# A change to a kernel

A Trainium2 kernel in Tile. Each change is traced through the code before it is run; then its result is given, and at the end why.

## The inputs

From the reference program:

~~~python
D_MODEL = 1024
BATCH = 1
SEQ = 1024
DEPTH = 1
D_MIX = 2 * D_MODEL
D_SSD = D_MIX // 2
SSD_HEAD_DIM = 64
SSD_HEADS = D_SSD // SSD_HEAD_DIM
SSD_GROUPS = 4
SSD_STATE = 128
SSD_CONV = 4
SSD_CHUNK = 128
D_POOL = D_MIX - D_SSD
POOL_WINDOWS = (2, 4, 8, 16)
POOL_GROUPS = len(POOL_WINDOWS)
POOL_GROUP_DIM = D_POOL // POOL_GROUPS
D_XBC = D_SSD + 2 * SSD_GROUPS * SSD_STATE
D_IN_PROJ = D_SSD + D_XBC + SSD_HEADS + D_POOL
D_FF = 2816
N_MOD = 9
FFN_RES = 0.5
EPS = 1e-6
kernel_name = "hybrid_ssd_pool_macaron_adaln"
_drawn_inputs = setup_inputs
def setup_inputs(seed: int = 0) -> dict:
    key = jax.random.key(seed)
    ks = jax.random.split(key, 32)
    f32 = jnp.float32
    def normal(k, shape, scale):
        return jax.random.normal(k, shape, f32) * scale
    dt0 = jnp.exp(jax.random.uniform(ks[9], (DEPTH, SSD_HEADS), f32,
                                     minval=np.log(1e-3), maxval=np.log(1e-1)))
    return {
        "x": normal(ks[0], (BATCH, SEQ, D_MODEL), 1.0),
        "c": normal(ks[1], (BATCH, D_MODEL), 1.0),
        "w_ada": normal(ks[2], (DEPTH, D_MODEL, N_MOD * D_MODEL), 0.5 * D_MODEL ** -0.5),
        "b_ada": normal(ks[3], (DEPTH, N_MOD * D_MODEL), 0.02),
        "ffn1_norm": 1.0 + normal(ks[4], (DEPTH, D_MODEL), 0.02),
        "ffn1_w_gate": normal(ks[5], (DEPTH, D_MODEL, D_FF), D_MODEL ** -0.5),
        "ffn1_w_up": normal(ks[6], (DEPTH, D_MODEL, D_FF), D_MODEL ** -0.5),
        "ffn1_w_down": normal(ks[7], (DEPTH, D_FF, D_MODEL), D_FF ** -0.5),
        "mix_norm": 1.0 + normal(ks[8], (DEPTH, D_MODEL), 0.02),
        "w_in": normal(ks[10], (DEPTH, D_MODEL, D_IN_PROJ), D_MODEL ** -0.5),
        "conv_w": normal(ks[11], (DEPTH, SSD_CONV, D_XBC), SSD_CONV ** -0.5),
        "conv_b": normal(ks[12], (DEPTH, D_XBC), 0.02),
        "dt_bias": dt0 + jnp.log(-jnp.expm1(-dt0)),
        "a_log": jnp.log(jax.random.uniform(ks[13], (DEPTH, SSD_HEADS), f32, minval=1.0, maxval=16.0)),
        "d_skip": 1.0 + normal(ks[14], (DEPTH, SSD_HEADS), 0.02),
        "ssd_norm_w": 1.0 + normal(ks[15], (DEPTH, D_SSD), 0.02),
        "pool_w": normal(ks[16], (DEPTH, POOL_GROUPS, POOL_GROUP_DIM, POOL_GROUP_DIM), POOL_GROUP_DIM ** -0.5),
        "pool_b": normal(ks[17], (DEPTH, POOL_GROUPS, POOL_GROUP_DIM), 0.02),
        "pool_scale": 1.0 + normal(ks[18], (DEPTH, D_POOL), 0.02),
        "w_out": normal(ks[19], (DEPTH, D_MIX, D_MODEL), D_MIX ** -0.5),
        "ffn2_norm": 1.0 + normal(ks[20], (DEPTH, D_MODEL), 0.02),
        "ffn2_w_gate": normal(ks[21], (DEPTH, D_MODEL, D_FF), D_MODEL ** -0.5),
        "ffn2_w_up": normal(ks[22], (DEPTH, D_MODEL, D_FF), D_MODEL ** -0.5),
        "ffn2_w_down": normal(ks[23], (DEPTH, D_FF, D_MODEL), D_FF ** -0.5),
        "final_norm": 1.0 + normal(ks[24], (D_MODEL,), 0.02),
    }
def setup_inputs(seed=0):
    import zlib
    import numpy as np
    out = dict(_drawn_inputs(seed))
    spreads = {}
    factors = {'ffn1_norm': 8.0,
     'mix_norm': 24.372,
     'conv_b': 200.0,
     'd_skip': 200.0,
     'ssd_norm_w': 200.0,
     'pool_b': 43.673,
     'pool_scale': 24.459,
     'ffn2_norm': 34.675,
     'final_norm': 22.601,
     'a_log': 3.176}
    for name, (base, spread) in spreads.items():
        noise = np.random.default_rng([zlib.crc32(name.encode()), seed]).standard_normal(out[name].shape)
        drawn = base * np.exp(spread * noise) if base else spread * noise
        out[name] = __import__('jax').numpy.asarray(drawn.astype(out[name].dtype))
    for name, factor in factors.items():
        out[name] = (out[name] * factor).astype(out[name].dtype)
    return out
~~~

## The kernel

This version passes the check below. Parts that the changes do not touch are left out, as marked.

~~~python
from contextlib import ExitStack
import concourse.bass as bass
import concourse.tile as tile
from concourse import mybir
from concourse._compat import with_exitstack
F32 = mybir.dt.float32
F32R = mybir.dt.float32r
AF = mybir.ActivationFunctionType
ALU = mybir.AluOpType
PSUM = bass.MemoryType.PSUM
DRAM = bass.MemoryType.DRAM
P = 128
D = 1024
T = 1024
HT = 512
KD = D // P
KH = KD // 2
DFF = 2816
NF = DFF // P
NQ = NF // 2
G = 4
NCH = HT // P
EPS = 1e-6
V_BADA = 0
V_N1 = 72
V_NM = 80
V_N2 = 88
V_NF = 96
V_CW = 104
V_CB = 168
V_DSK = 184
V_SNW = 192
V_PB = 200
V_PS = 208
V_ALOG = 216
V_DTB = 280
NV = 281
@with_exitstack
def hybrid_layer(ctx: ExitStack, tc: tile.TileContext, xT, c_bc, wada, vecs, cst,
                 gu1, dn1, win, wdt, poolw, wout, gu2, dn2, outT):
    nc = tc.nc
    sb = ctx.enter_context(tc.tile_pool(name="sb", bufs=1, side="left"))
    ps = ctx.enter_context(tc.tile_pool(name="ps", bufs=8, space=PSUM))
    dr = ctx.enter_context(tc.tile_pool(name="dr", bufs=2, space=DRAM))
    def bank():
        return ps.tile([P, HT], F32, name="pb", tag="pb")
    cur = {}
    def open_pool(key, name, side):
        cm = tc.tile_pool(name=name, bufs=1, side=side, reuse_waits="tile")
        cur[key] = cm.__enter__()
        cur[key + "!"] = cm
    def close_pool(key):
        cur.pop(key + "!").__exit__(None, None, None)
        del cur[key]
    def t2(nm):
        pool, bufs = cur["t2"]
        return pool.tile([P, HT], F32, name=nm, tag="t2", bufs=bufs)
    def pair(nm):
        return cur["hid"].tile([P, 2, HT], F32R, name=nm, tag="hid", bufs=8)
    open_pool("ffn", "ffn1", "left")
    cur["t2"] = (cur["ffn"], 9)
    vec = sb.tile([P, NV], F32, name="vec")
    cbc = cur["ffn"].tile([P, D], F32, name="cbc", tag="cbc", bufs=1)
    crow = sb.tile([1, D], F32, name="crow", tag="raw", bufs=4)
    nc.sync.dma_start(out=crow, in_=c_bc)
    xt = [[None, None] for _ in range(KD)]
    def load_x(hf):
        for d in range(KD):
            t = sb.tile([P, HT], F32, name=f"x{d}_{hf}")
            nc.sync.dma_start(out=t, in_=xT[d, :, hf * HT:(hf + 1) * HT])
            xt[d][hf] = t
    load_x(0)
    nc.sync.dma_start(out=vec, in_=vecs)
    ones = sb.tile([P, P], F32, name="ones")
    nc.vector.memset(ones, 1.0)
    epsc = sb.tile([P, 1], F32, name="epsc")
    nc.vector.memset(epsc, EPS)
    def warm_ln():
        t = sb.tile([P, 1], F32, name="warm", tag="warm", bufs=2)
        i = nc.scalar.activation(out=t, in_=epsc, func=AF.Sqrt)
        tc.keep_in_program_order(i)
    def tt(out, a, b, op):
        nc.vector.tensor_tensor(out=out, in0=a, in1=b, op=op)
    def split(dst, src):
        nc.scalar.copy(out=dst[:, 0, :], in_=src)
        nc.vector.tensor_tensor(out=dst[:, 1, :], in0=src, in1=dst[:, 0, :].bitcast(F32), op=ALU.subtract)
    def full(t, n):
        return t[:, n, :].bitcast(F32)
    KINDS = {"w": 6, "tw": 8, "wo": 4, "w0": 14}
    stream = []
    state = {"emitted": 0, "limit": 1 << 30}
    class Blk:
        def __init__(self, make, kind):
            self.make, self.kind = make, kind
            self.src = self.w = None
        def load(self):
            if self.src is None:
                self.src = self.make()
        def prep(self):
            self.load()
            k = self.kind
            if k == "w0":
                self.w = cur["ffnB"].tile([P, 2, HT], F32R, name="w0", tag="hb", bufs=20)
            else:
                pool = {"tw": "ph2", "wo": "hid"}.get(k)
                pool = sb if pool is None else cur[pool]
                self.w = pool.tile([P, 2, HT], F32R, name=k, tag=k, bufs=KINDS[k])
            nc.scalar.copy(out=self.w[:, 0, :], in_=self.src)
            nc.vector.tensor_tensor(out=self.w[:, 1, :], in0=self.src, in1=self.w[:, 0, :].bitcast(F32),
                                    op=ALU.subtract)
            self.src = None
    def queue(make, kind="w"):
        b = Blk(make, kind)
        b.idx = len(stream)
        stream.append(b)
        return b
    def use(b, base=None):
        base = (b if base is None else base).idx
        live = {k: 0 for k in KINDS}
        for x in stream[base:state["emitted"]]:
            live[x.kind] += 1
        while state["emitted"] < min(len(stream), state["limit"]):
            x = stream[state["emitted"]]
            if live[x.kind] >= KINDS[x.kind]:
                break
            x.prep()
            live[x.kind] += 1
            state["emitted"] += 1
        return b.w
    def raw_tile():
        return sb.tile([P, D], F32, name="wraw", tag="raw", bufs=4)
    def half_src(src, h):
        def make():
            t = sb.tile([P, HT], F32, name="wraw", tag="raw", bufs=4)
            nc.sync.dma_start(out=t, in_=src[:, h * HT:(h + 1) * HT])
            return t
        return make
    class Unit:
        def __init__(self, src):
            got = {}
            def raw(h):
                if not got:
                    got["t"] = raw_tile()
                    nc.sync.dma_start(out=got["t"], in_=src)
                return got["t"][:, h * HT:(h + 1) * HT]
            self.b = [queue(lambda h=h: raw(h)) for h in range(2)]
    def mmw(out, w, col, m, act, start, stop, c=slice(0, HT)):
        whi = w[:, 0, col:col + m]
        wlo = w[:, 1, col:col + m]
        nc.tensor.matmul(out=out, lhsT=whi, rhs=act[:, 0, c], start=start, stop=False, skip_group_check=True)
        nc.tensor.matmul(out=out, lhsT=whi, rhs=act[:, 1, c], start=False, stop=False, skip_group_check=True)
        nc.tensor.matmul(out=out, lhsT=wlo, rhs=act[:, 0, c], start=False, stop=stop, skip_group_check=True)
    def mm3(out, u, col, m, act, start, stop):
        b = u[col // HT]
        mmw(out, b.w, col % HT, m, act, start, stop)
    plan = {}
    def add(key, src):
        plan[key] = Unit(src)
    def unit(u):
        use(u.b[0])
        return u.b
    class Combo:
        def __init__(self, src0, src1, early):
            self.src, self.early = (src0, src1), early
            self.raw = [None, None]
            self.s = {}
            self.blk = {}
        def part(self, i, h):
            if self.raw[i] is None:
                self.raw[i] = raw_tile()
                nc.sync.dma_start(out=self.raw[i], in_=self.src[i])
            return self.raw[i][:, h * HT:(h + 1) * HT]
        def make(self, n):
            if n in "12":
                if self.early:
                    return half_src(self.src[0], int(n) - 1)()
                return self.part(0, int(n) - 1)
            if not self.s:
                a11, a12, a21, a22 = (self.part(i, h) for i in range(2) for h in range(2))
                s = self.s = {k: cur["ffn"].tile([P, HT], F32, name="ws", tag="ws", bufs=4) for k in "5673"}
                tt(s["5"], a21, a22, ALU.add)
                tt(s["6"], s["5"], a11, ALU.subtract)
                tt(s["7"], a11, a21, ALU.subtract)
                tt(s["3"], a12, s["6"], ALU.subtract)
            return self.part(1, 1) if n == "4" else self.s[n]
        def plan(self, n, kind="w"):
            self.blk[n] = queue(lambda: self.make(n), kind)
            return self.blk[n]
    M_ORDER = "3254176"
    M_A = {"1": ("11", "22", 1), "2": ("21", "22", 1), "3": ("11",), "4": ("22",), "5": ("11", "12", 1),
           "6": ("21", "11", -1), "7": ("12", "22", -1)}
    class FFN:
        def __init__(self, nm, gu, dn, gate, pairs, group, ahead):
            self.nm, self.gu, self.dn, self.gate = nm, gu, dn, gate
            self.pairs, self.group = pairs, group
            cs = self.combos = [Combo(gu[m, 2 * q], gu[m, 2 * q + 1], 2 * (q - pairs) + m < ahead)
                                for q in range(pairs, NQ) for m in range(2)]
            self.first = len(stream)
            self.blk = {}
            with_c0 = self.with_c0 = "12" if len(group) < 6 else "1"
            for h in range(2):
                for t in group:
                    self.plan_tile(t, 0, h, "w0")
                if len(with_c0) > h:
                    cs[0].plan("12"[h], "w0")
            rest = [(q, m, i) for q in range(pairs) for m in range(2) for i in range(2)]
            a = [(q, m, i) for q, m, i in rest if q == 0]
            self.steps = [(0, p) for p in "12" if p not in with_c0]
            self.steps += [("tile", t, 0) for t in rest if t not in group]
            self.steps += [(i, p) for i in range(1, ahead) for p in "12"]
            self.steps += [("group", a, 1)] + [("tile", t, 1) for t in rest if t not in a]
            for i in range(len(cs)):
                self.steps += [(i, p) for p in ("65734" if i < ahead else "1265734")]
            for s in self.steps:
                if s[0] == "tile":
                    for h in range(2):
                        self.plan_tile(s[1], s[2], h)
                elif s[0] == "group":
                    for h in range(2):
                        for t in s[1]:
# ... lines 221 to 230 left out
            self.spill = {}
        def plan_tile(self, t, hf, h, kind="w"):
            q, m, i = t
            self.blk[t, hf, h] = queue(half_src(self.gu[m, 2 * q + i], h), kind)
        def landing(self, M, nm, bufs):
            if M == "3":
                return sb.tile([P, HT], F32, name=nm, tag="raw", bufs=4)
            return cur["ph2"].tile([P, HT], F32, name=nm, tag=nm, bufs=bufs)
        def make_w(self, M, q):
            ts = []
            for a in M_A[M][:2]:
                t = self.landing(M, "dw", 6)
                r, h = int(a[0]) - 1, int(a[1]) - 1
                nc.sync.dma_start(out=t, in_=self.dn[2 * q + h, :, r * HT:(r + 1) * HT])
                ts.append(t)
            if len(ts) == 2:
                tt(ts[0], ts[0], ts[1], ALU.add if M_A[M][2] == 1 else ALU.subtract)
            return ts[0]
        def make_t(self, M, q):
            t = self.landing(M, "dth", 4)
            nc.sync.dma_start(out=t, in_=self.spill[M, q])
            return t
        def halloc(self, first=False):
            if first:
                return cur["ffn"].tile([P, 2, HT], F32R, name="h", tag="h", bufs=8)
            return cur["ffnB"].tile([P, 2, HT], F32R, name="h", tag="hb", bufs=20)
        def first_half(self, d, t):
            self.b["1" if d < KH else "2", d % KH] = x = self.halloc(True)
            split(x, t)
        def second_half(self, d, t):
            k = d % KH
            x = self.halloc()
            split(x, t)
            if d < KH:
                self.b12[k] = x
                return
            self.b["3", k] = x
            t11, t12, t21 = xt[k][0], xt[k][1], xt[d][0]
            tt(t11, t12, t11, ALU.subtract)
            tt(t12, t, t12, ALU.subtract)
            tt(t, t, t11, ALU.subtract)
            tt(t21, t21, t, ALU.subtract)
            for n, s in (("6", t), ("5", t11), ("7", t12)):
                self.b[n, k] = y = self.halloc()
                split(y, s)
        def fourth(self, k):
            self.b["4", k] = y = self.halloc()
            split(y, xt[k + KH][0])
        def start(self):
            self.b, self.b12, self.hid, self.sil = {}, {}, {}, {}
            self.xs = {}
        def save_x(self, d, hf):
            t = self.xs[d, hf] = dr.tile([P, HT], F32, name=f"xs{d}_{hf}", bufs=1)
            nc.sync.dma_start(out=t, in_=xt[d][hf])
        def reload_x(self, n):
            d, hf = n // 2, n % 2
            nc.sync.dma_start(out=xt[d][hf], in_=self.xs[d, hf] if self.xs else xT[d, :, hf * HT:(hf + 1) * HT])
        def act(self, hf, d):
            if hf == 0:
                return self.b["1" if d < KH else "2", d % KH]
            return self.b12[d] if d < KH else self.b["3", d - KH]
        def run_group(self, ts, hf, side, c=None):
            bs = [bank() for _ in ts]
            for d in range(KD):
                h, k = d // KH, d % KH
                base = self.blk[ts[0], hf, h]
                for b, t in zip(bs, ts):
                    mmw(b, use(self.blk[t, hf, h], base), k * P, P, self.act(hf, d), d == 0, d == KD - 1)
                p = "12"[h]
                if c is not None and p in self.with_c0:
                    if k == 0:
                        o = bank()
                        if h:
                            c.alpha = o
                        else:
                            c.beta = o
                    mmw(o, use(c.blk[p], base), k * P, P, self.act(hf, d), k == 0, k == KH - 1)
                    if k == KH - 1:
                        self.after(0, c, p)
                side(d)
            for b, t in zip(bs, ts):
                self.put_plain(t, hf, b)
        def run_tile(self, t, hf):
            b = bank()
            for d in range(KD):
                mmw(b, use(self.blk[t, hf, d // KH]), (d % KH) * P, P, self.act(hf, d), d == 0, d == KD - 1)
            self.put_plain(t, hf, b)
        def put_plain(self, t, hf, b):
            q, m, i = t
            if m == 0:
                s = self.sil[q, i, hf] = t2("s")
                nc.scalar.activation(out=s, in_=b, func=AF.Silu)
                return
            s = self.hid[q, i, hf] = self.sil.pop((q, i, hf))
            tt(s, s, b, ALU.mult)
            if hf == 1 and i == 1:
                self.spill_pair(q)
        def store(self, M, q, t):
            d = self.spill[M, q] = dr.tile([P, HT], F32, name=f"sp{self.nm}_{M}_{q}", bufs=1)
            nc.sync.dma_start(out=d, in_=t)
        def spill_pair(self, q):
            b11, b12, b21, b22 = (self.hid.pop((q, i, hf)) for i in range(2) for hf in range(2))
            self.store("2", q, b11)
            self.store("5", q, b22)
            for n, (M, x, y, op, o) in enumerate((("6", b11, b12, ALU.add, None), ("3", b12, b22, ALU.subtract, b12),
                                                  ("7", b21, b22, ALU.add, None), ("4", b21, b11, ALU.subtract, b21),
                                                  ("1", b11, b22, ALU.add, None))):
                if o is None:
                    if q < self.pairs:
                        o = t2("sp")
                    else:
                        j = (q % 2) * 3 + n // 2
                        o = xt[j // 2][j % 2]
                tt(o, x, y, op)
                self.store(M, q, o)
        def phase1(self, side):
            cs = self.combos
            state["limit"] = self.second
            self.run_group(self.group, 0, lambda d: side("p0", d), cs[0])
            for n, s in enumerate(self.steps):
                if s[0] == "tile":
                    self.run_tile(s[1], s[2])
                    continue
                if s[0] == "group":
                    self.run_group(s[1], s[2], lambda d: side("p1", d))
                    continue
                i, p = s
                c = cs[i]
                if p == "1":
                    c.beta = bank()
                    dst = c.beta
                elif p == "2":
                    dst = c.alpha = bank()
                elif p == "5":
                    dst = c.gamma = bank()
                else:
                    dst = c.gamma if p == "3" else c.beta
                w = use(c.blk[p])
                for k in range(KH):
                    mmw(dst, w, k * P, P, self.b[p, k], p in "125" and k == 0, k == KH - 1)
                self.after(i, c, p)
                side("c", n)
                if 60 <= n < 80 and n % 2 == 0:
                    self.reload_x(6 + (n - 60) // 2)
            for n in range(6):
                self.reload_x(n)
        def put(self, i, r, hf, src, psum):
            q = self.pairs + i // 2
            if i % 2 == 0:
                s = t2("s") if psum else src
                nc.scalar.activation(out=s, in_=src, func=AF.Silu)
                self.sil[q, r, hf] = s
            else:
                s = self.sil.pop((q, r, hf))
                tt(s, s, src, ALU.mult)
                self.hid[q, r, hf] = s
        def after(self, i, c, p):
            if p == "1":
                c.u1 = t2("u1")
                nc.scalar.copy(out=c.u1, in_=c.beta)
            elif p == "2":
                tt(c.u1, c.u1, c.alpha, ALU.add)
                self.put(i, 0, 0, c.u1, False)
            elif p == "6":
                c.u2 = t2("u2")
                nc.scalar.copy(out=c.u2, in_=c.beta)
            elif p == "5":
                c.g = t2("g5")
                nc.scalar.copy(out=c.g, in_=c.gamma)
            elif p == "7":
                u3 = t2("u3")
                nc.scalar.copy(out=u3, in_=c.beta)
                tt(u3, u3, c.g, ALU.add)
                self.put(i, 1, 1, u3, False)
            elif p == "3":
                tt(c.u2, c.u2, c.gamma, ALU.add)
                self.put(i, 0, 1, c.u2, False)
            elif p == "4":
                self.put(i, 1, 0, c.beta, True)
                if i % 2 == 1:
                    self.spill_pair(self.pairs + i // 2)
        def phase2(self, last, between, parts=None):
            g = [mods[self.gate * KD + d] for d in range(KD)]
            def upd(d, hf, src):
                nc.vector.scalar_tensor_tensor(out=xt[d][hf], in0=src, scalar=g[d], in1=xt[d][hf],
                                               op0=ALU.mult, op1=ALU.add)
            w = [cur["ph2"].tile([P, HT], F32, name="acw", tag="acw", bufs=4) for _ in range(4)]
            r = [cur["ph2"].tile([P, HT], F32, name="acr", tag="acr", bufs=4) for _ in range(4)]
# ... lines 419 to 471 left out
    def mix_order(g):
        return [8 + 2 * g, 9 + 2 * g, 16 + g, 20 + g, 2 * g, 2 * g + 1]
    def add_out(hf, k0):
        plan[hf, "out", k0] = [[queue(half_src(wout[k], h), "w" if h or (hf == 1 and k0 >= 8) else "wo")
                                 for k in range(k0, k0 + 4)] for h in range(2)]
    def plan_mix(hf):
# ... lines 478 to 490 left out
        add_out(hf, 12)
    ffn1 = FFN("1", gu1, dn1, 2, 2, [(0, 0, 0), (0, 0, 1), (0, 1, 0), (0, 1, 1), (1, 0, 0), (1, 0, 1)], 2)
    plan_mix(0)
    plan_mix(1)
    ffn2 = FFN("2", gu2, dn2, 8, 1, [(0, 0, 0), (0, 0, 1), (0, 1, 0), (0, 1, 1)], 4)
    mods = {}
    def ada_raw(j, big=False):
        if big:
            raw = cur["ffnB"].tile([P, 2, HT], F32R, name="araw", tag="hb", bufs=20)
            raw = raw.rearrange("p a b -> p (a b)").bitcast(F32)
        else:
            raw = sb.tile([P, D], F32, name="araw", tag="raw", bufs=4)
        nc.sync.dma_start(out=raw, in_=wada[j])
        return raw
    def ada(j, raw):
        acc = sb.tile([P, 1], F32, name=f"mod{j}")
        nc.vector.scalar_tensor_tensor(out=raw, in0=raw, scalar=1.0, in1=cbc, op0=ALU.mult,
                                       op1=ALU.mult, accum_out=acc)
        m = j // KD
        k = j % KD
        e = nc.gpsimd
        b = vec[:, V_BADA + j:V_BADA + j + 1]
        if m in (1, 4, 7):
            nw = {1: V_N1, 4: V_NM, 7: V_N2}[m] + k
            e.tensor_scalar(out=acc, in0=acc, scalar1=b, scalar2=1.0, op0=ALU.add, op1=ALU.add)
            e.tensor_tensor(out=acc, in0=acc, in1=vec[:, nw:nw + 1], op=ALU.mult)
        elif m in (2, 8):
            e.tensor_scalar(out=acc, in0=acc, scalar1=b, scalar2=0.5, op0=ALU.add, op1=ALU.mult)
        else:
            e.tensor_tensor(out=acc, in0=acc, in1=b, op=ALU.add)
        mods[j] = acc
    def rstd(psb, inv_n, n=HT):
        v = t2("rv")[:, :n]
        y = sb.tile([P, HT], F32, name="ry", tag="nrm", bufs=2)[:, :n]
        nc.scalar.activation(out=y, in_=psb, func=AF.Sqrt, scale=inv_n, bias=epsc)
        nc.vector.tensor_scalar(out=v, in0=psb, scalar1=inv_n, scalar2=EPS, op0=ALU.mult, op1=ALU.add)
        nc.vector.reciprocal(out=y, in_=y)
        nc.vector.scalar_tensor_tensor(out=v, in0=v, scalar=-0.5, in1=y, op0=ALU.mult, op1=ALU.mult)
        nc.vector.tensor_tensor(out=v, in0=v, in1=y, op=ALU.mult)
        nc.vector.scalar_tensor_tensor(out=y, in0=v, scalar=1.5, in1=y, op0=ALU.add, op1=ALU.mult)
        return y
    class Stat:
        def __init__(self, inv_n):
            self.acc = None
            self.inv_n = inv_n
            self.y = None
        def add_pair(self, i, n, ts, side=None):
            if i == 0:
                self.bank = bank()
            qs = [t2("sq"), t2("sq")]
            for q, t in zip(qs, ts):
                nc.scalar.activation(out=q, in_=t, func=AF.Square)
            if i + 2 < n:
                nc.vector.tensor_tensor(out=qs[1], in0=qs[0], in1=qs[1], op=ALU.add)
                qs = qs[1:]
            if side is not None:
                side(i // 2)
            for q in qs:
                nc.tensor.matmul(out=self.bank, lhsT=ones, rhs=q, start=i == 0, stop=i + 2 == n and q is qs[-1])
            self.last = qs[-1]
        def add_pairs(self, ts, cb2):
            def side(j):
                if j < 2:
                    nc.vector.tensor_copy(out=cbc[:, j * HT:(j + 1) * HT], in_=cb2[j])
            for i in range(0, len(ts), 2):
                self.add_pair(i, len(ts), ts[i:i + 2], side)
        def fin_pairs(self):
            self.y = rstd(self.bank, self.inv_n)
        def add_part(self, ts, c):
            b = bank()
            nc.tensor.matmul(out=b[:, c], lhsT=ones, rhs=self.acc[:, c], start=True, stop=False)
            for i, t in enumerate(ts):
                q = t2("sq")
                nc.scalar.activation(out=q[:, c], in_=t[:, c], func=AF.Square)
                nc.tensor.matmul(out=b[:, c], lhsT=ones, rhs=q[:, c], start=False, stop=i == len(ts) - 1)
            n = c.stop - c.start
            with tc.high_priority(200):
                return rstd(b[:, c], self.inv_n, n)
        def add(self, t):
            q = t2("sq")
            nc.scalar.activation(out=q, in_=t, func=AF.Square)
            if self.acc is not None:
                nc.vector.tensor_tensor(out=q, in0=q, in1=self.acc, op=ALU.add)
            self.acc = q
        def finish(self):
            b = bank()
            nc.tensor.matmul(out=b, lhsT=ones, rhs=self.acc, start=True, stop=True)
            with tc.high_priority(200):
                self.y = rstd(b, self.inv_n)
    class Norm:
        def __init__(self, hf, sub, put=None):
            self.hf, self.sub, self.put = hf, sub, put
            self.stat = Stat(1.0 / D)
            self.h = [None] * KD
        def sq(self, d):
            self.stat.add(xt[d][self.hf])
        def fin(self):
            self.stat.finish()
        def mk(self, d):
            t = t2("xn")
            nc.vector.tensor_tensor(out=t, in0=xt[d][self.hf], in1=self.stat.y, op=ALU.mult)
            o = t if self.put is None else xt[d][self.hf]
            nc.scalar.activation(out=o, in_=t, func=AF.Identity, scale=mods[(3 * self.sub + 1) * KD + d],
                                 bias=mods[3 * self.sub * KD + d])
            if self.put is not None:
                self.put(d, o)
                return
            self.h[d] = cur["mixA"].tile([P, 2, HT], F32R, name="h", tag="hm", bufs=8)
            split(self.h[d], t)
    class Ride:
        def __init__(self):
            self.now = 0
            self.q = {}
        def at(self, when, fn):
            assert when >= self.now
            self.q.setdefault(when, []).append(fn)
        def tick(self):
            for fn in self.q.pop(self.now, []):
                fn()
            self.now += 1
    ride = Ride()
    def down(tiles, us, gate, hf, after=None, tick=False):
        n = len(tiles)
        for d in range(KD):
            b = bank()
            for i in range(n):
                mmw(b, use(us[d // KH][i], us[d // KH][0]), (d % KH) * P, P, tiles[i], i == 0, i == n - 1)
            nc.vector.scalar_tensor_tensor(out=xt[d][hf], in0=b, scalar=mods[gate * KD + d], in1=xt[d][hf],
                                           op0=ALU.mult, op1=ALU.add)
            if after is not None:
                after(d)
            if tick and d % 2 == 1:
                ride.tick()
    n1 = [Norm(0, 0, ffn1.first_half), Norm(1, 0, ffn1.second_half)]
    raws = {}
    open_pool("ffnB", "ffn1b", "right")
    def ada_pair(k):
        for j in (8 + k, k):
            raws[j] = ada_raw(j, True)
    ffn1.start()
    with tc.manual_schedule(engines={mybir.EngineType.Activation, mybir.EngineType.DVE}):
        nc.scalar.activation(out=crow, in_=crow, func=AF.Silu)
        cb2 = [bank(), bank()]
        for j in range(2):
            nc.tensor.matmul(out=cb2[j], lhsT=ones[:1, :], rhs=crow[:, j * HT:(j + 1) * HT], start=True, stop=True)
        ada_pair(0)
        n1[0].stat.add_pairs([xt[d][0] for d in range(KD)], cb2)
        warm_ln()
        for b in stream[:3]:
            b.load()
        ada_pair(1)
        for j in (8, 0):
            ada(j, raws[j])
        q = n1[0].stat.last
        idle = bank()
        for _ in range(6):
            nc.tensor.matmul(out=idle, lhsT=ones, rhs=q, start=True, stop=True)
        n1[0].stat.fin_pairs()
        n1[0].mk(0)
        for b in stream[:7]:
            b.prep()
        state["emitted"] = 7
    for k in range(1, KD):
        if k + 1 < KD:
            ada_pair(k + 1)
        for j in (8 + k, k):
            ada(j, raws[j])
        n1[0].mk(k)
        for b in stream[state["emitted"]:min(14, state["emitted"] + 2)]:
            b.prep()
            state["emitted"] += 1
        if k == 3:
            load_x(1)
    ada_next = [16]
    def prep_dt():
        for i, t in enumerate((tri, trs, ident)):
            nc.sync.dma_start(out=t, in_=cst[:, i * P:(i + 1) * P])
        nc.sync.dma_start(out=icnt, in_=cst[:, 3 * P:3 * P + 16])
        tc.keep_in_program_order(nc.scalar.activation(out=aexp, in_=vec[:, V_ALOG:V_ALOG + 64], func=AF.Exp))
        dtraw = sb.tile([P, KD, 16], F32, name="dtraw", tag="raw", bufs=4)
        nc.sync.dma_start(out=dtraw.rearrange("p k m -> p (k m)"), in_=wdt)
        nc.scalar.copy(out=dtw[:, :, :16], in_=dtraw)
        nc.vector.tensor_tensor(out=dtw[:, :, 16:], in0=dtraw, in1=dtw[:, :, :16].bitcast(F32), op=ALU.subtract)
    def side1(where, k):
        if where == "p0":
            if 2 <= k <= 5:
                with tc.high_priority(150):
                    i = 2 * k - 4
                    n1[1].stat.add_pair(i, KD, [xt[i][1], xt[i + 1][1]])
                    if k == 5:
                        n1[1].stat.fin_pairs()
            elif k == 7:
                for d in range(KD):
                    n1[1].mk(d)
                for d in range(KH):
                    ffn1.fourth(d)
        elif where == "c" and k >= 14:
            if ada_next[0] < 72 and k % 2 == 0:
                ada(ada_next[0], ada_raw(ada_next[0]))
                ada_next[0] += 1
    def between1(n, q):
        if (n, q) == (3, 0):
            prep_dt()
        elif (n, q) == (6, 4):
            nm[0].fin()
            for k in range(KD):
                nm[0].mk(k)
    nm = [Norm(0, 1), Norm(1, 1)]
    def last1(hf, d):
        if hf == 0:
            nm[0].sq(d)
    ffn1.phase1(side1)
    close_pool("ffn")
    close_pool("ffnB")
    open_pool("mixA", "mixA", "left")
    mA = cur["mixA"]
    tri = mA.tile([P, P], F32, name="tri")
    trs = mA.tile([P, P], F32, name="trs")
    ident = mA.tile([P, P], F32, name="ident")
    icnt = mA.tile([P, 16], F32, name="icnt")
    aexp = mA.tile([P, 64], F32, name="aexp")
    dtw = mA.tile([P, KD, 32], F32R, name="dtw")
    open_pool("ph2", "ph2", "right")
    cur["t2"] = (mA, 8)
    ffn1.phase2(last1, between1)
    close_pool("ph2")
    open_pool("hid", "hidp", "right")
    open_pool("mix", "mix", "left")
    mp = cur["mix"]
    halo = sb.tile([P, 16, 3], F32, name="halo")
    uhalo = sb.tile([P, KD, 15], F32, name="uhalo")
    spers = mp.tile([P, G, 2 * P], F32, name="spers")
    def small(nm):
        return mp.tile([P, 64], F32, name=nm, tag="s64", bufs=8)
    def proj(hf, m, h):
        u = unit(plan[(hf, "in", m)])
        b = bank()
        for k in range(KD):
            mm3(b, u, k * P, P, h[k], k == 0, k == KD - 1)
        return b
    def dt_stages(h, res):
        S = {}
        def mm():
            b = bank()
            for k in range(KD):
                nc.tensor.matmul(out=b[:32, :], lhsT=dtw[:, k, :], rhs=h[k][:, 0, :], start=k == 0, stop=False)
                nc.tensor.matmul(out=b[:16, :], lhsT=dtw[:, k, :16], rhs=h[k][:, 1, :], start=False,
                                 stop=k == KD - 1)
            dtc = t2("dtc")
            nc.scalar.activation(out=dtc[:32, :], in_=b[:32, :], func=AF.Identity,
                                 bias=vec[:32, V_DTB:V_DTB + 1])
            S["dtc"] = dtc
        def softplus():
# ... lines 744 to 764 left out
            dt = mp.tile([P, 64], F32, name="dt", tag="dt", bufs=2)
# ... lines 766 to 769 left out
        def cums():
            b2 = bank()
            nc.tensor.matmul(out=b2[:, 0:64], lhsT=tri, rhs=S["adt"], start=True, stop=True)
            nc.tensor.matmul(out=b2[:, 64:128], lhsT=trs, rhs=S["adt"], start=True, stop=True)
            acs = mp.tile([P, 64], F32, name="acs", tag="acs", bufs=2)
            dds = mp.tile([P, 64], F32, name="dds", tag="dds", bufs=2)
            nc.vector.tensor_copy(out=acs, in_=b2[:, 0:64])
            nc.scalar.activation(out=dds, in_=b2[:, 64:128], func=AF.Exp)
            nc.vector.tensor_tensor(out=dds, in0=dds, in1=res["dt"], op=ALU.mult)
            res["acs"], res["dds"] = acs, dds
        def spill():
            b3 = bank()
            nc.tensor.transpose(out=b3[:64, :P], in_=res["acs"], identity=ident)
            acsT = mp.tile([64, P], F32, name="acsT", tag="acsT", bufs=1)
            nc.vector.tensor_copy(out=acsT, in_=b3[:64, :P])
            scr = dr.tile([64, P], F32, name="scr")
            nc.sync.dma_start(out=scr, in_=acsT)
            res["scr"] = scr
        return mm, softplus, cums, spill
    def g2(nm):
        return mp.tile([P, HT], F32, name=nm, tag="g2", bufs=10)
# ... lines 791 to 803 left out
    class SSD:
        def __init__(self, hf, g, tl, dtp, outs):
            self.hf, self.g, self.tl, self.dtp, self.outs = hf, g, tl, dtp, outs
        def load(self):
            g, scr = self.g, self.dtp["scr"]
            self.dec = mp.tile([P, 16, P], F32, name="dec", tag="dec", bufs=1)
            nc.sync.dma_start(out=self.dec.rearrange("p a b -> p (a b)"),
                              in_=scr[g * 16:(g + 1) * 16, :].rearrange("a b -> (a b)")
                              .rearrange("(o n) -> o n", o=1).broadcast_to([P, 16 * P]))
            self.sd = []
            v = scr[g * 16:(g + 1) * 16, :].rearrange("(c r) l -> r c l", r=4)
            for j in range(2):
                t = mp.tile([P, NCH, P], F32, name="sd", tag="sd", bufs=2)
                for r in range(2):
                    nc.sync.dma_start(out=t[r * 64:(r + 1) * 64],
                                      in_=v[2 * j + r:2 * j + r + 1].broadcast_to([64, NCH, P]))
                self.sd.append(t)
        def tr(self):
            g, tl = self.g, self.tl
            self.xdt = cur["hid"].tile([P, NCH, 2 * P], F32, name="xdt", tag="hid", bufs=8)
            self.xds = cur["hid"].tile([P, NCH, 2 * P], F32, name="xds", tag="hid", bufs=8)
# ... lines 825 to 842 left out
        def decay(self):
            dec, g, acs = self.dec, self.g, self.dtp["acs"]
            self.cd = small("cd")
            nc.scalar.activation(out=self.cd[:, :16], in_=dec[:, :, P - 1], func=AF.Exp)
            for j in range(2):
                nc.scalar.activation(out=self.sd[j], in_=self.sd[j], func=AF.Exp)
            for a in range(16):
                nc.scalar.activation(out=dec[:, a, :], in_=dec[:, a, :], func=AF.Relu, scale=-1.0,
                                     bias=acs[:, g * 16 + a:g * 16 + a + 1])
            nc.scalar.activation(out=dec, in_=dec, func=AF.Exp, scale=-1.0)
        def cb(self):
            bT, cT = self.tl[2:4]
            b = bank()
            for c in range(NCH):
                s = slice(c * P, (c + 1) * P)
                nc.tensor.matmul(out=b[:, s], lhsT=bT[:, s], rhs=cT[:, s], start=True, stop=True)
            self.cbm = t2("cbm")
            nc.vector.tensor_tensor(out=self.cbm.rearrange("p (c l) -> p c l", l=P),
                                    in0=b.rearrange("p (c l) -> p c l", l=P),
                                    in1=tri.unsqueeze(1).broadcast_to([P, NCH, P]), op=ALU.mult)
        def score(self):
            d4 = self.dec.rearrange("p (c r) l -> p c r l", r=4)
            nc.vector.tensor_tensor(out=d4, in0=d4,
                                    in1=self.cbm.rearrange("p (c l) -> p c l", l=P).unsqueeze(2)
                                    .broadcast_to([P, NCH, 4, P]), op=ALU.mult)
        def states(self):
            self.bs = []
            for cp in range(2):
                b = bank()
                for ci in range(2):
                    c = 2 * cp + ci
                    if self.hf == 1 and c == NCH - 1:
                        continue
                    nc.tensor.matmul(out=b[:, ci * 256:(ci + 1) * 256], lhsT=self.bt[:, c * P:(c + 1) * P],
                                     rhs=self.xds[:, c, :], start=True, stop=True)
                self.bs.append(b)
        def recur(self):
            hf, g, cd = self.hf, self.g, self.cd
            prev = self.prev = cur["hid"].tile([P, NCH, 2 * P], F32, name="prev", tag="hid", bufs=8)
# ... lines 882 to 919 left out
        def sq(self):
            self.st = Stat(1.0 / 256)
            for j in range(2):
                self.st.add(self.tl[4 + j])
        def fin(self):
            self.st.finish()
        def out(self, j):
            z = self.tl[4 + j]
            nw = vec[:, V_SNW + 2 * self.g + j:V_SNW + 2 * self.g + j + 1]
            nc.vector.scalar_tensor_tensor(out=z, in0=z, scalar=nw, in1=self.st.y, op0=ALU.mult, op1=ALU.mult)
            t = pair("yss")
            split(t, z)
            self.outs[2 * self.g + j] = t
        def schedule(self, e):
            def hot(fn):
                def f():
                    with tc.high_priority(150):
                        fn()
                return f
            for off, fn in ((-1, self.load), (-1, self.tr), (0, self.cb), (1, self.states), (1, self.decay),
                            (2, hot(self.recur)), (3, self.score), (4, lambda: self.y(0)), (5, lambda: self.y(1)),
                            (5, self.sq), (6, self.fin), (7, lambda: self.out(0)), (7, lambda: self.out(1))):
                ride.at(e + off, fn)
    def pool_diff(hf, t, b):
        w = 2 << (t // 2)
        E = 16
        ut = mp.tile([P, E + HT], F32, name="ut", tag="g2", bufs=10)
# ... lines 947 to 952 left out
        cur, st, off = ut, 1, 1
        while st < w:
            nxt = mp.tile([P, E + HT], F32, name="us", tag="g2", bufs=10)
# ... lines 956 to 981 left out
    def mixer_half(hf, norm):
# ... lines 983 to 1002 left out
        def wo(k0):
            return plan[hf, "out", k0]
# ... lines 1005 to 1010 left out
        held = proj(hf, 28, h)
# ... lines 1012 to 1020 left out
        if hf == 1:
            close_pool("mix")
            close_pool("mixA")
            open_pool("ffn", "ffn2", "left")
            cur["t2"] = (cur["ffn"], 9)
        def late(d):
            if d == 6:
                nxt.fin()
            elif d == 3:
                pool_out(hf, 2, dps[:2], pouts)
            elif d == 5:
                pool_out(hf, 3, dps[2:], pouts)
        down([pouts[k] for k in range(4)], wo(8), 5, hf, late)
        def later(d):
            nxt.mk(d)
            ffn2.save_x(d, hf)
            if hf == 1:
                mix["n2"][1].sq(d)
        down([pouts[k] for k in range(4, 8)], wo(12), 5, hf, later)
    mix = {}
    n2 = mix["n2"] = [Norm(0, 2, ffn2.first_half), Norm(1, 2, ffn2.second_half)]
    mix["next"] = nm[1]
    ffn2.start()
    state["limit"] = ffn2.first
    mixer_half(0, nm[0])
    mix["next"] = n2[0]
    mixer_half(1, nm[1])
    close_pool("hid")
    open_pool("ffnB", "ffn2b", "right")
    def side2(where, k):
        if where == "p0":
            if k == 0:
                n2[1].fin()
            elif k == 2:
                for d in range(KD):
                    n2[1].mk(d)
                for d in range(KH):
                    ffn2.fourth(d)
    fin = [Stat(1.0 / D), Stat(1.0 / D)]
    def store(hf, d):
        o = t2("o")
        nc.vector.scalar_tensor_tensor(out=o, in0=xt[d][hf], scalar=vec[:, V_NF + d:V_NF + d + 1], in1=fin[hf].y,
                                       op0=ALU.mult, op1=ALU.mult)
        nc.sync.dma_start(out=outT[d, :, hf * HT:(hf + 1) * HT], in_=o)
    def last2(hf, d):
        if hf == 0:
            fin[0].add(xt[d][0])
        elif d < 4:
            fin[1].add(xt[d][1])
    ends = []
    def parts2(c):
        ends.append((c, fin[1].add_part([xt[d][1] for d in range(4, 8)], c)))
    ffn2.phase1(side2)
    close_pool("ffn")
    close_pool("ffnB")
    open_pool("ph2", "ph2", "right")
    cur["t2"] = (cur["ph2"], 8)
    def between2(n, q):
        if (n, q) == (6, 4):
            fin[0].finish()
            for k in range(KD):
                store(0, k)
    ffn2.phase2(last2, between2, parts2)
    for c, y in ends:
        for d in range(KD):
            o = t2("o")[:, c]
            nc.vector.scalar_tensor_tensor(out=o, in0=xt[d][1][:, c], scalar=vec[:, V_NF + d:V_NF + d + 1], in1=y,
                                           op0=ALU.mult, op1=ALU.mult)
            nc.sync.dma_start(out=outT[d, :, HT + c.start:HT + c.stop], in_=o)
    close_pool("ph2")
def _pack(i):
    import numpy as np
    f = lambda n: np.asarray(i[n], dtype=None)
    a = {}
    a["xT"] = f("x")[0].T.reshape(KD, P, T)
# ... lines 1096 to 1120 left out
_ORDER = ["xT", "c_bc", "wada", "vecs", "cst", "gu1", "dn1", "win", "wdt", "poolw", "wout", "gu2", "dn2"]
def kernel(**inputs):
# ... lines 1123 to 1130 left out
    for name in _ORDER:
        a = packed[name]
        arrays[f"in_{name}_dram"] = a
        args.append(nc.dram_tensor(f"in_{name}_dram", a.shape, _mybir.dt.from_np(a.dtype), kind="ExternalInput").ap())
    args.append(nc.dram_tensor("out_0_dram", (KD, P, T), _mybir.dt.float32, kind="ExternalOutput").ap())
# ... lines 1136 to 1141 left out
~~~

## The check

Each version is built for the chip and then run in the instruction-level simulator with its race detector on. The run must end, and the outputs must be finite and agree with the reference within bounds. A version can fail by a data race, a semaphore race, a deadlock, NaN or inf, wrong values, a read of memory that it has not written, or a refusal by the build. The simulator fills memory that was never written with NaN and refuses most reads of bytes that still belong to an earlier tile. Tile gives a tile its slot at its first write; tiles of one tag take their slots in the order in which the code first writes them, while other ready work may be reordered; a deadlock over slots is found when the kernel is built. The race detector takes semaphore waits and drains, with what follows from them, as order. Queue order serves between TensorE's matmuls and transposes, except in the row-tile case below; on another engine it does not order a compute instruction's write after an earlier compute instruction's read, whatever the distance. It also counts as data races, when nothing orders them, two engines on one PSUM bank and 32-partition quadrant, reads included; two matmuls from different row tiles of one tiling mode into one bank and quadrant; and two Pool instructions in which different Q7 cores both read or both write the same 16 partitions, the cores being counted from each operand's start partition. A wait on an engine's compute instruction covers its earlier compute instructions. Most reads of SBUF or PSUM bytes last written under another tensor's name are refused, padding included.

## Change 1, to the kernel above

~~~diff
--- before.py
+++ after.py
@@ -72,6 +72,15 @@
     load_x(0)
     nc.sync.dma_start(out=vec, in_=vecs)
     ones = sb.tile([P, P], F32, name="ones")
+    vb = sb.tile([P, 5 * KD], F32, name="vb")
+    def bias_columns():
+        for i, (m, n) in enumerate(((1, V_N1), (4, V_NM), (7, V_N2), (2, None), (8, None))):
+            o, b = vb[:, i * KD:(i + 1) * KD], vec[:, V_BADA + m * KD:V_BADA + (m + 1) * KD]
+            if n is None:
+                nc.vector.tensor_scalar(out=o, in0=b, scalar1=0.5, scalar2=None, op0=ALU.mult)
+            else:
+                nc.vector.scalar_tensor_tensor(out=o, in0=b, scalar=1.0, in1=vec[:, n:n + KD], op0=ALU.add,
+                                               op1=ALU.mult)
     nc.vector.memset(ones, 1.0)
     epsc = sb.tile([P, 1], F32, name="epsc")
     nc.vector.memset(epsc, EPS)
@@ -94,7 +103,10 @@
             self.make, self.kind = make, kind
             self.src = self.w = None
         def load(self):
-            if self.src is None:
+            if self.src is None and self.kind == "w0" and self.idx % 2:
+                self.src = cur["ffn"].tile([P, HT], F32, name="ws", tag="ws", bufs=4)
+                nc.sync.dma_start(out=self.src, in_=self.make(True))
+            elif self.src is None:
                 self.src = self.make()
         def prep(self):
             self.load()
@@ -130,9 +142,12 @@
     def raw_tile():
         return sb.tile([P, D], F32, name="wraw", tag="raw", bufs=4)
     def half_src(src, h):
-        def make():
+        def make(where=False):
+            s = src[:, h * HT:(h + 1) * HT]
+            if where:
+                return s
             t = sb.tile([P, HT], F32, name="wraw", tag="raw", bufs=4)
-            nc.sync.dma_start(out=t, in_=src[:, h * HT:(h + 1) * HT])
+            nc.sync.dma_start(out=t, in_=s)
             return t
         return make
     class Unit:
@@ -170,10 +185,10 @@
                 self.raw[i] = raw_tile()
                 nc.sync.dma_start(out=self.raw[i], in_=self.src[i])
             return self.raw[i][:, h * HT:(h + 1) * HT]
-        def make(self, n):
+        def make(self, n, where=False):
             if n in "12":
                 if self.early:
-                    return half_src(self.src[0], int(n) - 1)()
+                    return half_src(self.src[0], int(n) - 1)(where)
                 return self.part(0, int(n) - 1)
             if not self.s:
                 a11, a12, a21, a22 = (self.part(i, h) for i in range(2) for h in range(2))
@@ -184,7 +199,7 @@
                 tt(s["3"], a12, s["6"], ALU.subtract)
             return self.part(1, 1) if n == "4" else self.s[n]
         def plan(self, n, kind="w"):
-            self.blk[n] = queue(lambda: self.make(n), kind)
+            self.blk[n] = queue(lambda *a: self.make(n, *a), kind)
             return self.blk[n]
     M_ORDER = "3254176"
     M_A = {"1": ("11", "22", 1), "2": ("21", "22", 1), "3": ("11",), "4": ("22",), "5": ("11", "12", 1),
@@ -265,17 +280,19 @@
                 self.b12[k] = x
                 return
             self.b["3", k] = x
-            t11, t12, t21 = xt[k][0], xt[k][1], xt[d][0]
-            tt(t11, t12, t11, ALU.subtract)
-            tt(t12, t, t12, ALU.subtract)
-            tt(t, t, t11, ALU.subtract)
-            tt(t21, t21, t, ALU.subtract)
-            for n, s in (("6", t), ("5", t11), ("7", t12)):
-                self.b[n, k] = y = self.halloc()
-                split(y, s)
-        def fourth(self, k):
-            self.b["4", k] = y = self.halloc()
-            split(y, xt[k + KH][0])
+        def spread(self, n):
+            k = n % KH
+            d = k + KH
+            t11, t12, t21, t22 = xt[k][0], xt[k][1], xt[d][0], xt[d][1]
+            if n < KH:
+                tt(t11, t12, t11, ALU.subtract)
+                tt(t12, t22, t12, ALU.subtract)
+                tt(t22, t22, t11, ALU.subtract)
+                tt(t21, t21, t22, ALU.subtract)
+                return
+            for m, t in {1: (("6", t22), ("5", t11)), 2: (("7", t12),), 3: (("4", t21),)}[n // KH]:
+                self.b[m, k] = y = self.halloc()
+                split(y, t)
         def start(self):
             self.b, self.b12, self.hid, self.sil = {}, {}, {}, {}
             self.xs = {}
@@ -350,6 +367,7 @@
             for n, s in enumerate(self.steps):
                 if s[0] == "tile":
                     self.run_tile(s[1], s[2])
+                    side("s", n)
                     continue
                 if s[0] == "group":
                     self.run_group(s[1], s[2], lambda d: side("p1", d))
@@ -369,6 +387,7 @@
                 for k in range(KH):
                     mmw(dst, w, k * P, P, self.b[p, k], p in "125" and k == 0, k == KH - 1)
                 self.after(i, c, p)
+                side("s", n)
                 side("c", n)
                 if 60 <= n < 80 and n % 2 == 0:
                     self.reload_x(6 + (n - 60) // 2)
@@ -508,16 +527,13 @@
                                        op1=ALU.mult, accum_out=acc)
         m = j // KD
         k = j % KD
-        e = nc.gpsimd
-        b = vec[:, V_BADA + j:V_BADA + j + 1]
-        if m in (1, 4, 7):
-            nw = {1: V_N1, 4: V_NM, 7: V_N2}[m] + k
-            e.tensor_scalar(out=acc, in0=acc, scalar1=b, scalar2=1.0, op0=ALU.add, op1=ALU.add)
-            e.tensor_tensor(out=acc, in0=acc, in1=vec[:, nw:nw + 1], op=ALU.mult)
-        elif m in (2, 8):
-            e.tensor_scalar(out=acc, in0=acc, scalar1=b, scalar2=0.5, op0=ALU.add, op1=ALU.mult)
-        else:
-            e.tensor_tensor(out=acc, in0=acc, in1=b, op=ALU.add)
+        i = {1: 0, 4: 1, 7: 2, 2: 3, 8: 4}.get(m)
+        scale = 1.0
+        bias = vec[:, V_BADA + j:V_BADA + j + 1]
+        if i is not None:
+            bias = vb[:, i * KD + k:i * KD + k + 1]
+            scale = 0.5 if i > 2 else vec[:, (V_N1, V_NM, V_N2)[i] + k:(V_N1, V_NM, V_N2)[i] + k + 1]
+        nc.scalar.activation(out=acc, in_=acc, func=AF.Identity, scale=scale, bias=bias)
         mods[j] = acc
     def rstd(psb, inv_n, n=HT):
         v = t2("rv")[:, :n]
@@ -633,12 +649,21 @@
         cb2 = [bank(), bank()]
         for j in range(2):
             nc.tensor.matmul(out=cb2[j], lhsT=ones[:1, :], rhs=crow[:, j * HT:(j + 1) * HT], start=True, stop=True)
-        ada_pair(0)
+        with tc.manual_schedule(engines={mybir.EngineType.SP}):
+            ada_pair(0)
+            for b in stream[:7]:
+                b.load()
+            ada_pair(1)
+            ada_pair(2)
+            for b in stream[7:14]:
+                b.load()
+            for k in range(3, KD):
+                ada_pair(k)
+                if k == 5:
+                    load_x(1)
         n1[0].stat.add_pairs([xt[d][0] for d in range(KD)], cb2)
         warm_ln()
-        for b in stream[:3]:
-            b.load()
-        ada_pair(1)
+        bias_columns()
         for j in (8, 0):
             ada(j, raws[j])
         q = n1[0].stat.last
@@ -651,16 +676,12 @@
             b.prep()
         state["emitted"] = 7
     for k in range(1, KD):
-        if k + 1 < KD:
-            ada_pair(k + 1)
         for j in (8 + k, k):
             ada(j, raws[j])
         n1[0].mk(k)
         for b in stream[state["emitted"]:min(14, state["emitted"] + 2)]:
             b.prep()
             state["emitted"] += 1
-        if k == 3:
-            load_x(1)
     ada_next = [16]
     def prep_dt():
         for i, t in enumerate((tri, trs, ident)):
@@ -679,11 +700,13 @@
                     n1[1].stat.add_pair(i, KD, [xt[i][1], xt[i + 1][1]])
                     if k == 5:
                         n1[1].stat.fin_pairs()
-            elif k == 7:
-                for d in range(KD):
-                    n1[1].mk(d)
-                for d in range(KH):
-                    ffn1.fourth(d)
+        elif where == "s" and k < 5:
+            for d in ((0, 1), (2, 3), (4, 5), (6,), (7,))[k]:
+                n1[1].mk(d)
+        elif where == "p1":
+            ffn1.spread(k)
+        elif where == "s" and 6 <= k < 14:
+            ffn1.spread(k + 2)
         elif where == "c" and k >= 14:
             if ada_next[0] < 72 and k % 2 == 0:
                 ada(ada_next[0], ada_raw(ada_next[0]))
@@ -1051,11 +1074,18 @@
         if where == "p0":
             if k == 0:
                 n2[1].fin()
-            elif k == 2:
-                for d in range(KD):
-                    n2[1].mk(d)
-                for d in range(KH):
-                    ffn2.fourth(d)
+            else:
+                n2[1].mk(k - 1)
+                if k == 7:
+                    n2[1].mk(7)
+        elif where == "s" and k < 6:
+            for i in ((0, 1), (2,), (3,), (4, 5), (6,), (7,))[k]:
+                ffn2.spread(i)
+        elif where == "p1" and k < 4:
+            ffn2.spread(8 + k)
+        elif where == "s" and 7 <= k < 8:
+            for i in range(12, 16):
+                ffn2.spread(i)
     fin = [Stat(1.0 / D), Stat(1.0 / D)]
     def store(hf, d):
         o = t2("o")
~~~

### Trace

1. Hunks in order.
- `vb` [P, 40] and `bias_columns()`: VectorE reads `vec`, writes `vb`.
- `Blk.load`: odd-index `w0` blocks land in tag `ws` (pool `ffn`, bufs=4); even ones stay in `raw` (bufs=4).
- `half_src.make`, `Combo.make`, `Combo.plan`: a `where` flag returns the DRAM slice.
- `second_half` loses its `tt` chain and splits; `fourth` becomes `spread(n)`, n = 0..15, on `xt` and tag `hb` (bufs=20).
- `phase1`: `side("s", n)` after tile and combo steps.
- `ada`: GpSimd ops become one ScalarE Identity on `acc`.
- Prologue: all 16 `araw` loads (`hb`), 14 block loads and `load_x(1)` move into a `manual_schedule` block for SP, nested in the ScalarE/VectorE block.
- `side1`, `side2`: new places for `mk` and `spread`.

2. `ada` arithmetic. For m in (1, 4, 7) the old value is (acc + b + 1)·nw; the new one is acc·nw + `vb`, with `vb` = (b + 1)·nw. For m in (2, 8) it is 0.5·acc + 0.5·b. `bias_columns()` runs before the first `ada`, after the `vec` DMA. Scale and bias are fp32 [P, 1] SBUF operands, as in `Norm.mk`. The values agree.

3. Do the landing tags fit? FFN1 plans 6 tiles at h=0 (idx 0..5), combo "1" (idx 6), 6 tiles at h=1 (idx 7..12); `with_c0` is "1", so there are 13 `w0` blocks. Idx 13 is step (0, "2"), planned in lines 221 to 230, which are left out; its kind is not `w0` by the printed `plan` default, so it loads into `raw`. Written order on SP:
- `raw`: `crow`, b0, b2, b4, b6, b8, b10, b12, b13.
- `ws`: b1, b3, b5, b7, b9, b11.
b6 is the fifth `raw` tile and needs `crow`'s slot, freed by the `cb2` matmuls. b8 needs b0's slot, b9 needs b1's (ws fifth), b10 b2's, b11 b3's, b12 b4's, b13 b6's. Each is freed by that block's `prep` (copy and subtract read `self.src`).

4. Does `hb` fit? With SP in program order, the `araw` tiles come as pairs 0, 1, 2 (6 tiles), then loads 7..13, then pairs 3..7 (10 tiles). In the passing code `araw` and `w0` tiles of tag `hb` interleaved; now the code writes all 16 `araw` first, and only then `w0` in `prep`: `self.w = cur["ffnB"].tile(..., tag="hb", bufs=20)`. Tiles of one tag are first written in code order, so `w0` of b0 is the 17th `hb` tile and comes after `araw` of pair 7 (j = 15, 7). The count of 20 slots is not the issue: 16 + 4 fit, and `ada(8)`, `ada(0)` free two more. The order is.

5. Follow the cycle.
- `prep` of b0: `nc.scalar.copy(out=self.w[:, 0, :], in_=self.src)` is the first write of `hb` tile 17; it follows the first write of `hb` tile 16, the DMA of `ada_pair(7)`.
- That DMA stands in the SP manual block after `for b in stream[7:14]: b.load()`.
- The load of b8 writes a `raw` tile, sixth of its tag. Slots hold b0, b2, b4, b6 once `crow` is gone, so b8 needs a release of b0's tile (or b2's, b4's, b6's).
- Each of those releases needs its `prep`, whose first instruction writes `hb` tile 17, 19, 21 or 23, all behind tile 16.
So b8's load waits for a `prep`, every `prep` waits for `ada_pair(7)`, and `ada_pair(7)` waits behind b8's load in SP's fixed order. The same holds through `ws`: b9 needs b1's `prep`, `hb` tile 18. No printed line breaks this: the only way out is for `ada_pair(3..7)` to pass b8 on SP, which the new `tc.manual_schedule(engines={mybir.EngineType.SP})` is written to forbid. Two independent cycles over slots result.

6. A second constraint in the same region, if `w0` writes could precede the later `araw` writes. Manual ScalarE order preps b0..b6 after `mk(0)`, needing `araw` 8 and 0 only; b8.. then load, pairs 3..7 follow. That would resolve. The finding of step 5 therefore rests on the per-tag write order, which is the stated rule.

7. Remaining places: FFN1 step indices. Steps: 0 = (0,"2"); 1, 2 = tiles (1,1,0), (1,1,1) at hf 0; 3, 4 = (1,"1"), (1,"2"); 5 = group at hf 1; 6..9 = four tiles at hf 1; 10..14 = combo 0 "65734". `side("s", 0..4)` makes all eight `mk(d)` before step 5 reads `b12` and `b["3"]`. The group calls `spread(0..7)`: `tt` chains, then "6" and "5" for k = 0..3. Steps 6..9 call `spread(8..11)`, giving "7". Steps 10..13 call `spread(12..15)`, giving `b["4", 0..3]`, complete after step 13; step 14 is p = "4" and reads them. Step 10 ("6"), 11 ("5") and 12 ("7") find their operands. The `tt` chain is the old one with `t` named `t22` = `xt[d][1]`, the tile `mk` writes; `b12` was split beforehand.

8. FFN2 indices. `with_c0` = "12", pairs = 1, the group covers all of `rest`. Steps 0..5 = combos 1..3 "12"; 6 = group; 7..11 = combo 0 "65734". `mk(0..7)` run in "p0". `spread(0..7)` run at steps 0..5, `spread(8..11)` in the group, `spread(12..15)` after step 7, before "4" at step 11. `spread` overwrites `xt[k][0]`, while the hf 0 products read the split copies `b["1"]`, `b["2"]`. No key is read before it is set.

9. `hb` live count later on. FFN1 at the end holds `b12` 4, "3" 4, "6", "5", "7", "4" 16; `b12` is last read at step 9, before "4" is allocated, so 20 remain. In FFN2 `b12` ends at step 6, "4" comes after step 7; before that 8 + 8 + 4 = 20 with the `w0` tiles of combos and group consumed in "p0". Tight, but it fits on the printed lines.

10. `ws` reuse: `Combo.make` allocates four `ws` tiles later, after the prologue tiles are prepped; same shape [P, HT]. In FFN2 odd `w0` loads go to `cur["ffn"]`, open since `mixer_half(1)`, and `state["limit"] = ffn2.first` holds them back until `phase1`.

11. Weighing. Arithmetic and step indices close. The one fault is the slot cycle of step 5, present on every schedule under the per-tag write order and SP's fixed order, and met before anything runs. The forecast is a deadlock over slots found at build; a pass would need Tile to let `w0` writes overtake the later `araw` loads.

Verdict before the run: it deadlocks (chance of passing: 30 in 100).

### Result

The version deadlocked.

~~~text
DeadlockException: Deadlock detected!
Tile wraw_132 (needed by I-133, InstDMACopy from kernel.py::150) is waiting for a slot of tag 'raw' of pool 'sb' (bufs=4); all of that tag's slots are held by wraw_108, wraw_112, wraw_116, wraw_120.
If the tiles on a line above must be live at the same time, raise bufs= for their tag or give some of them another tag.
  line 1166, in kernel: with _tile.TileContext(nc) as tc:
~~~

## Trying a fix

Step 5 found this fault: `wraw_132` is b8's raw tile, and its holders `wraw_108`, `wraw_112`, `wraw_116` and `wraw_120` are those of b0, b2, b4 and b6. The repair tried next lets their preps precede the later `araw` loads in tag `hb`, and block loads 7 to 13.

~~~diff
--- before.py
+++ after.py
@@ -656,10 +656,4 @@
             ada_pair(1)
             ada_pair(2)
-            for b in stream[7:14]:
-                b.load()
-            for k in range(3, KD):
-                ada_pair(k)
-                if k == 5:
-                    load_x(1)
         n1[0].stat.add_pairs([xt[d][0] for d in range(KD)], cb2)
         warm_ln()
@@ -676,5 +670,12 @@
             b.prep()
         state["emitted"] = 7
+        with tc.manual_schedule(engines={mybir.EngineType.SP}):
+            for b in stream[7:14]:
+                b.load()
     for k in range(1, KD):
+        if k + 2 < KD:
+            ada_pair(k + 2)
+        if k == 3:
+            load_x(1)
         for j in (8 + k, k):
             ada(j, raws[j])
~~~

Preps b0 to b6 now follow six `araw` tiles in `hb`, so they release the slots that the later block loads need. The tight point is pair 7: 16 `araw` and at most 14 `w0` tiles, less ten already released, make exactly 20. Every slot wait then points backwards in the code. The remaining risk is a fault in the moved `mk` and `spread` calls that the build deadlock hid. Chance of passing: 77 in 100.

The patched version passed the check.

The run confirms that the slot cycle is gone and that the moved `mk` and `spread` calls pass; the patched version was not run on a chip. The patch cures the fault for the check. It gives up part of the fixed SP order: pairs 3 to 7 and `load_x(1)` return to the `k` loop outside any SP block, and block loads 7 to 13 come after the seven preps. Coding pairs 3 to 7 after the preps breaks the cycle of step 5; whether the block loads had to move as well was not tried. With the 13 `w0` blocks of step 3 the `hb` count at pair 7 is 19, not exactly 20; 20 would need block 13, whose planning is left out, to be a `w0` block.

## Why change 1 failed

Tile's rule decides the case: tiles of one tag are first written in the order in which the code writes them, so a free `hb` slot does not let a `w0` tile pass an `araw` tile coded earlier. The message shows only the `raw` edge; the `hb` order and the SP order that close the cycle come from the code and that rule. Before the change only `stream[:3]` was loaded ahead, each later block inside its own `prep`.

On a chip. The build stops while the instructions are being ordered, so no program exists and nothing reaches a chip.

The trace in hindsight. Step 5 decided it, on the per-tag order from step 4. Step 4's "The count of 20 slots is not the issue" is not borne out by its sum: that leaves room for six `w0` tiles, but the block codes seven preps before the next `ada`, and 16 + 7 less two is 21. The message does not report this shortage, and the patched version codes only six `araw` tiles ahead of those preps. Step 2 is false in "Scale and bias are fp32 [P, 1] SBUF operands": the scale is the immediate 0.5 for m in (2, 8) and 1.0 for m in (0, 3, 5, 6), which leaves the values as stated. Step 3's account of idx 13 rests on left-out lines, and the cycle at b8 does not need it. The result settles step 6's doubt: the preps did not overtake. The `ws` cycle through b9 is not reported; the patched version removes it too, b9's load following the preps. That version keeps `ada`, `spread` and the `hb` counts of steps 2 and 7 to 9.

To carry over. When loads are hoisted into a fixed-order block, count each tag's tiles against `bufs`. For each load past the count, check that no instruction that frees its slot waits in any way, such as by data, by a held slot, by the write order of a tag or by the fixed order of an engine, for anything placed after that load in the block.
